# A change to a kernel

A Trainium2 kernel in Tile for eight cores. Each change is traced through the code before it is run; then its result is given, and at the end why.

## The reference

~~~python
import jax, jax.numpy as jnp
from jax import lax
import numpy as np
D_MODEL = 1024
BATCH = 1
SEQ = 512
DEPTH = 2
CHUNK = 128
SGU_GROUPS = 8
SGU_WIDTH = D_MODEL
SGU_GROUP_DIM = SGU_WIDTH // SGU_GROUPS
SB_HEADS = 8
SB_HEAD_DIM = 128
SB_WIDTH = SB_HEADS * SB_HEAD_DIM
Q_BLOCK = 128
D_FF = 4 * D_MODEL
CONV_WIDTH = 3
N_MOD = 6
EPS = 1e-6
IN_COLS = 2 * SGU_WIDTH + 3 * SB_WIDTH + 2 * D_MODEL
kernel_name = "hybrid_sgu_stickbreaking_convffn_trunk"
def _rmsnorm(x, g):
    xf = x.astype(jnp.float32)
    y = xf * lax.rsqrt(jnp.mean(xf * xf, axis=-1, keepdims=True) + EPS)
    return (y * g.astype(jnp.float32)).astype(x.dtype)
def _layernorm(x, g):
    xf = x.astype(jnp.float32)
    mu = jnp.mean(xf, axis=-1, keepdims=True)
    var = jnp.mean(jnp.square(xf - mu), axis=-1, keepdims=True)
    return ((xf - mu) * lax.rsqrt(var + EPS) * g.astype(jnp.float32)).astype(x.dtype)
def _modulate(h, shift, scale):
    return h * (1.0 + scale[:, None, :]) + shift[:, None, :]
def _chunked_sgu(u, v, g_sgu, w_spatial, b_spatial):
    b, s, _ = v.shape
    vn = _layernorm(v, g_sgu)
    vc = vn.reshape(b, s // CHUNK, CHUNK, SGU_GROUPS, SGU_GROUP_DIM)
    causal = jnp.tril(jnp.ones((CHUNK, CHUNK), dtype=bool))
    w_masked = jnp.where(causal[None], w_spatial, 0.0).astype(v.dtype)
    f = jnp.einsum('gts,bcsgd->bctgd', w_masked, vc)
    f = f + jnp.transpose(b_spatial, (1, 0)).astype(v.dtype)[None, None, :, :, None]
    return u * f.reshape(b, s, SGU_WIDTH)
def _stick_breaking_attention(q, k, v):
    b, h, s, dh = q.shape
    nb = s // Q_BLOCK
    scale = SB_HEAD_DIM ** -0.5
    qf = q.astype(jnp.float32) * scale
    kf = k.astype(jnp.float32)
    vf = v.astype(jnp.float32)
    outs = []
    for i in range(nb):
        kv_len = (i + 1) * Q_BLOCK
        qb = qf[:, :, i * Q_BLOCK:kv_len]
        z = jnp.einsum('bhqd,bhkd->bhqk', qb, kf[:, :, :kv_len])
        q_pos = i * Q_BLOCK + jnp.arange(Q_BLOCK)
        mask = jnp.arange(kv_len)[None, :] < q_pos[:, None]
        log_1m_beta = jnp.where(mask, jax.nn.log_sigmoid(-z), 0.0)
        suffix = lax.cumsum(log_1m_beta, axis=3, reverse=True)
        attn = jnp.exp(jnp.where(mask, z + suffix, -jnp.inf))
        outs.append(jnp.einsum('bhqk,bhkd->bhqd', attn, vf[:, :, :kv_len]))
    out = jnp.concatenate(outs, axis=2)
    out = jnp.transpose(out, (0, 2, 1, 3)).reshape(b, s, h * dh)
    return out.astype(v.dtype)
def _token_mixer(h, w_in, g_sgu, w_spatial, b_spatial, w_a_out, w_b_out, w_o):
    b, s, _ = h.shape
    proj = h @ w_in
    split_at = np.cumsum([SGU_WIDTH, SGU_WIDTH, SB_WIDTH, SB_WIDTH, SB_WIDTH, D_MODEL])
    u_a, v_a, q_b, k_b, v_b, gate_a, gate_b = jnp.split(proj, split_at, axis=-1)
    y_a = _chunked_sgu(jax.nn.gelu(u_a, approximate=False), jax.nn.gelu(v_a, approximate=False),
                       g_sgu, w_spatial, b_spatial) @ w_a_out
    to_heads = lambda t: jnp.transpose(t.reshape(b, s, SB_HEADS, SB_HEAD_DIM), (0, 2, 1, 3))
    y_b = _stick_breaking_attention(to_heads(q_b), to_heads(k_b), to_heads(v_b)) @ w_b_out
    merged = jax.nn.sigmoid(gate_a) * y_a + jax.nn.sigmoid(gate_b) * y_b
    return merged @ w_o
def _conv_ffn(h, w_up, conv_w, conv_b, w_down):
    s = h.shape[1]
    up = h @ w_up
    up_p = jnp.pad(up, ((0, 0), (CONV_WIDTH - 1, 0), (0, 0)))
    conv = conv_b[None, None, :]
    for kk in range(CONV_WIDTH):
        conv = conv + conv_w[kk][None, None, :] * up_p[:, kk:kk + s, :]
    a, bval = jnp.split(conv, 2, axis=-1)
    return (jax.nn.gelu(a, approximate=True) * bval) @ w_down
def setup_float32(seed: int = 0) -> dict:
    key = jax.random.key(0)
    ks = jax.random.split(key, 20)
    L, D = DEPTH, D_MODEL
    nrm = lambda k, shape, sc: jax.random.normal(k, shape, jnp.float32) * sc
    return {
        "x": nrm(ks[0], (BATCH, SEQ, D), 1.0),
        "c": nrm(ks[1], (BATCH, D), 1.0),
        "w_ada": nrm(ks[2], (L, D, N_MOD * D), 0.1 * D ** -0.5),
        "b_ada": nrm(ks[3], (L, N_MOD * D), 0.05),
        "g_pre_mix": 1.0 + nrm(ks[4], (L, D), 0.05),
        "g_post_mix": 1.0 + nrm(ks[5], (L, D), 0.05),
        "g_pre_ffn": 1.0 + nrm(ks[6], (L, D), 0.05),
        "g_post_ffn": 1.0 + nrm(ks[7], (L, D), 0.05),
        "w_in": nrm(ks[8], (L, D, IN_COLS), D ** -0.5),
        "g_sgu": 1.0 + nrm(ks[9], (L, SGU_WIDTH), 0.05),
        "w_spatial": nrm(ks[10], (L, SGU_GROUPS, CHUNK, CHUNK), CHUNK ** -0.5),
        "b_spatial": 1.0 + nrm(ks[11], (L, SGU_GROUPS, CHUNK), 0.1),
        "w_a_out": nrm(ks[12], (L, SGU_WIDTH, D), SGU_WIDTH ** -0.5),
        "w_b_out": nrm(ks[13], (L, SB_WIDTH, D), SB_WIDTH ** -0.5),
        "w_o": nrm(ks[14], (L, D, D), D ** -0.5),
        "w_up": nrm(ks[15], (L, D, 2 * D_FF), D ** -0.5),
        "conv_w": nrm(ks[16], (L, CONV_WIDTH, 2 * D_FF), CONV_WIDTH ** -0.5),
        "conv_b": nrm(ks[17], (L, 2 * D_FF), 0.02),
        "w_down": nrm(ks[18], (L, D_FF, D), D_FF ** -0.5),
    }
def reference_float32(x, c, w_ada, b_ada, g_pre_mix, g_post_mix, g_pre_ffn, g_post_ffn,
              w_in, g_sgu, w_spatial, b_spatial, w_a_out, w_b_out, w_o,
              w_up, conv_w, conv_b, w_down):
    c_act = jax.nn.silu(c)
    for l in range(DEPTH):
        mod = c_act @ w_ada[l] + b_ada[l]
        shift_m, scale_m, gate_m, shift_f, scale_f, gate_f = jnp.split(mod, N_MOD, axis=-1)
        h = _modulate(_rmsnorm(x, g_pre_mix[l]), shift_m, scale_m)
        y = _token_mixer(h, w_in[l], g_sgu[l], w_spatial[l], b_spatial[l],
                         w_a_out[l], w_b_out[l], w_o[l])
        x = x + (1.0 + gate_m)[:, None, :] * _rmsnorm(y, g_post_mix[l])
        h = _modulate(_rmsnorm(x, g_pre_ffn[l]), shift_f, scale_f)
        y = _conv_ffn(h, w_up[l], conv_w[l], conv_b[l], w_down[l])
        x = x + (1.0 + gate_f)[:, None, :] * _rmsnorm(y, g_post_ffn[l])
    return x
_drawn_inputs = setup_float32
def setup_float32(seed=0):
    import zlib
    import numpy as np
    out = dict(_drawn_inputs(seed))
    spreads = {}
    factors = {}
    for name, (base, spread) in spreads.items():
        noise = np.random.default_rng([zlib.crc32(name.encode()), seed]).standard_normal(out[name].shape)
        drawn = base * np.exp(spread * noise) if base else spread * noise
        out[name] = __import__('jax').numpy.asarray(drawn.astype(out[name].dtype))
    for name, factor in factors.items():
        out[name] = (out[name] * factor).astype(out[name].dtype)
    return out
def setup_inputs():
    return {k: jnp.asarray(v).astype(jnp.bfloat16) for k, v in setup_float32(0).items()}
def reference(**inputs):
    out = reference_float32(**{k: v.astype(jnp.float32) for k, v in inputs.items()})
    return jax.tree.map(lambda v: v.astype(jnp.bfloat16), out)
~~~

## The kernel

This version passes the check below. Parts that the changes do not touch are left out, as marked.

~~~python
from contextlib import ExitStack
import numpy as np
import ml_dtypes
import concourse.bass as bass
from concourse import mybir
C3 = ("core_a", "core_b", "hbm")
AF = mybir.ActivationFunctionType
ALU = mybir.AluOpType
BF = mybir.dt.bfloat16
F32 = mybir.dt.float32
I32 = mybir.dt.int32
EPS = 1e-6
GROUPS = [list(range(8))]
NOSYNC = mybir.DependencyInfo(mybir.DependencyClass.NoSync, mybir.DependencyReason.DATA)
SYNC = mybir.DependencyInfo(mybir.DependencyClass.Sync, mybir.DependencyReason.DATA)
def input_shard_spec():
    return {
        "w_a_out": (None, None, C3),
        "w_b_out": (None, None, C3),
        "w_o": (None, C3, None),
        "w_down": (None, C3, None),
        "w_spatial": (None, C3, None, None),
        "b_spatial": (None, C3, None),
        "g_sgu": (None, C3),
    }
# ... lines 26 to 40 left out
def kernel(tc, ins, outs):
    nc = tc.nc
    pid = nc.sync.partition_id()
    V, S, P, T = nc.vector, nc.scalar, nc.gpsimd, nc.tensor
    with (
# ... lines 46 to 48 left out
        tc.tile_pool(name="drm", bufs=1, space=bass.MemoryType.DRAM) as dp,
# ... lines 50 to 52 left out
    ):
        loads, depth, gate = [], [6], []
        def ld(out, in_):
            d = nc.sync.dma_start(out=out, in_=in_)
            if len(loads) >= depth[0]:
                tc.add_manual_dep(d.ins, loads[-depth[0]].ins.name, SYNC, reason="load depth")
            if gate:
                tc.add_manual_dep(d.ins, gate.pop().ins.name, SYNC, reason="load gate")
            loads.append(d)
            return d
        gathered = {n + str(l): xp.tile([128, 8, nt], F32, name=f"e_{n}{l}")
                    for l in range(2) for n, nt in (("a0", 2), ("a1", 4))}
        hmix, hffn, ufa, ata = ([xp.tile([128, 8, 256], BF, name=f"{n}{h}") for h in range(2)]
                                for n in ("hmix", "hffn", "ufa", "ata"))
        stall = [xp.tile([128, 8, 4], F32, name=f"sta{h}") for h in range(2)]
        rcm = [xp.tile([128, 2, 1024], BF, name=f"rcm{h}") for h in range(2)]
        oall = [dp.tile([8, 32, 1024], BF, name=f"oall{h}") for h in range(2)]
        landing = [*gathered.values(), *hmix, *hffn, *ufa, *ata, *stall, *rcm, *oall]
        cc = everything.enter_context(tc.collective(replica_groups=GROUPS, shared_outs=[t[:] for t in landing], sems=34))
        sems = iter(cc.sems)
        def exchange(out, in_, pattern, acquire, a2a=False):
            s = next(sems)
            inc = cc.remote_dma_broadcast_einops(out, in_, remote_sem=s, **{"rearrange" if a2a else "repeat": pattern})
            cc.wait_inc(s, inc, acquire=[acquire])
        ctab = nc.inline_tensor(_const_table(), name="ctab")
        cst = wp.tile([128, 128 * 8 + 16], BF, name="cst")
        crow = wp.tile([128, 8], BF, name="crow")
        ld(crow[:], ins["c"][0].rearrange("(p k) -> p k", k=8))
        ada0, ada1 = [None, None], [None, None]
        def load_ada0(l):
            ada0[l] = wp.tile([128, 8, 256], BF, name=f"ada0_{l}", tag="ada0")
            src = ins["w_ada"][l, :, 0:2048].rearrange("(p k) (r c) -> p k r c", k=8, r=8)
            ld(ada0[l][:], src[:, :, bass.ds(pid, 1), :].rearrange("p k r c -> p k (r c)"))
        def load_ada1(l):
            ada1[l] = wp.tile([128, 8, 512], BF, name=f"ada1_{l}", tag="ada1")
            src = ins["w_ada"][l, :, 2048:6144].rearrange("(p k) (r c) -> p k r c", k=8, r=8)
            for h in range(2):
                ld(ada1[l][:, 4 * h:4 * h + 4], src[:, 4 * h:4 * h + 4, bass.ds(pid, 1), :].rearrange("p k r c -> p k (r c)"))
        load_ada0(0)
        x0 = wp.tile([32, 2, 1024], BF, name="x0")
# ... lines 93 to 97 left out
        rows = wp.tile([64, 128], BF, name="rows")
        rows2 = wp.tile([128, 128], BF, name="rows2")
        cvr = wp.tile([16, 512], BF, name="cvr")
        wsp = wp.tile([128, 2, 128], BF, name="wsp")
        bsp = wp.tile([128, 2, 128], BF, name="bsp")
        nc.sync.dma_start(out=rows2[0:96, :], in_=ins["b_ada"].rearrange("l (k c) -> (l k) c", c=128))
        for v, nm, q in ((0, "g_pre_mix", nc.scalar), (1, "g_post_mix", nc.scalar), (2, "g_pre_ffn", nc.gpsimd), (3, "g_post_ffn", nc.gpsimd)):
            q.dma_start(out=rows[16 * v:16 * v + 16, :], in_=ins[nm].rearrange("l (k c) -> (l k) c", c=128))
        S.preload_act_table_set("gelu_and_others")
        kon = wp.tile([128, 2], F32, name="kon")
# ... lines 108 to 110 left out
        win = [wp.tile([128, 8, 7, 128], BF, name=f"win{l}", tag=f"win{l}") for l in range(2)]
        wao = [wp.tile([128, 8, 128], BF, name=f"wao{l}") for l in range(2)]
        wbo = [wp.tile([128, 8, 128], BF, name=f"wbo{l}") for l in range(2)]
        woo = [wp.tile([128, 1024], BF, name=f"woo{l}") for l in range(2)]
        wup = [wp.tile([128, 8, 2, 512], BF, name="wup0"), None]
        wdn = [wp.tile([128, 4, 1024], BF, name=f"wdn{l}") for l in range(2)]
        def load_win(l):
            v = ins["w_in"][l].rearrange("(k p) (s r c) -> p k s r c", p=128, s=7, r=8)
            for s in (1, 4, 0, 5, 6, 2, 3):
                ld(win[l][:, :, s], v[:, :, s, bass.ds(pid, 1), :].rearrange("p k r c -> p k (r c)"))
        def load_mix(l):
            ld(wao[l][:], ins["w_a_out"][l].rearrange("(k p) n -> p k n", p=128))
            ld(wbo[l][:], ins["w_b_out"][l].rearrange("(k p) n -> p k n", p=128))
            ld(woo[l][:], ins["w_o"][l])
        def load_ffn(l):
            if l == 1:
                wup[1] = wp.tile([128, 8, 2, 512], BF, name="wup1", tag="win0")
            v = ins["w_up"][l].rearrange("(k p) (s r c) -> p k s r c", p=128, s=2, r=8)
            for k in range(0, 8, 2):
                for s in range(2):
                    ld(wup[l][:, k:k + 2, s], v[:, k:k + 2, s, bass.ds(pid, 1), :].rearrange("p k r c -> p k (r c)"))
            for j in range(0, 4, 2):
                ld(wdn[l][:, j:j + 2], ins["w_down"][l].rearrange("(j p) n -> p j n", p=128)[:, j:j + 2])
        depth[0] = 2
        load_win(0)
        nc.sync.dma_start(out=bsp[:], in_=ins["b_spatial"].rearrange("l o t -> o l t").broadcast_to([128, 2, 128]))
        nc.sync.dma_start(out=cvr[0:12, :], in_=ins["conv_w"].rearrange("l kk (s r f) -> (l kk s) r f", s=2, r=8)[
            :, bass.ds(pid, 1)].rearrange("a r f -> a (r f)"))
        nc.sync.dma_start(out=cvr[12:16, :], in_=ins["conv_b"].rearrange("l (s r f) -> (l s) r f", s=2, r=8)[
            :, bass.ds(pid, 1)].rearrange("a r f -> a (r f)"))
        load_ada1(0)
        load_mix(0)
        load_ffn(0)
        rT = wp.tile([128, 64], F32, name="rT")
        rT2 = wp.tile([128, 98], F32, name="rT2")
        cvT = wp.tile([128, 16, 4], F32, name="cvT")
        wst = wp.tile([128, 2, 128], BF, name="wst")
        def small_first():
            pr2 = psm.tile([128, 98], F32, name="pr2", tag="ps")
            T.matmul(pr2[:], rows2[0:98, :], cst[0:98, 0:98], start=True, stop=True)
            V.tensor_copy(rT2[:], pr2[:])
            pr = psm.tile([128, 64], F32, name="pr", tag="ps")
            T.matmul(pr[:], rows[:], cst[0:64, 0:64], start=True, stop=True)
            V.tensor_copy(rT[:], pr[:])
        def small_wsp():
            pw = psm.tile([128, 2, 128], F32, name="pw", tag="ps")
            for l in range(2):
                T.matmul(pw[:, l], wsp[:, l], ident, start=True, stop=True)
            V.tensor_tensor(wst[:], pw[:], lower.unsqueeze(1).broadcast_to([128, 2, 128]), ALU.mult)
        def small_conv():
            pc = psm.tile([128, 4, 16], F32, name="pc", tag="ps")
            for j in range(4):
                T.matmul(pc[:, j], cvr[:, j * 128:j * 128 + 128], cst[0:16, 0:16], start=True, stop=True)
            V.tensor_copy(cvT[:], pc[:].rearrange("p j i -> p i j"))
        def gvec(v, l):
            return rT[:, (v * 2 + l) * 8:(v * 2 + l) * 8 + 8]
        def convw(l, kk):
            o = (l * 3 + kk) * 2
            return cvT[:, o:o + 2].rearrange("p s j -> p (s j)")
        def convb(l):
            return cvT[:, 12 + 2 * l:14 + 2 * l].rearrange("p s j -> p (s j)")
        cth = wp.tile([128, 8], F32, name="cth")
        S.activation(cth[:], crow[:], AF.Tanh, scale=0.5)
        csg = wp.tile([128, 8], F32, name="csg")
        V.tensor_scalar(csg[:], cth[:], 0.5, 0.5, ALU.mult, ALU.add)
        cact = wp.tile([128, 8], BF, name="cact")
        V.tensor_tensor(cact[:], csg[:], crow[:], ALU.mult)
        raw = {}
        def ada_send(l, piece):
            w, nt = (ada0[l], 2) if piece == 0 else (ada1[l], 4)
            name = f"a{piece}{l}"
            ps = psm.tile([128, nt], F32, name="ps_" + name, tag="ps")
            for j in range(nt):
                for k in range(8):
                    T.matmul(ps[:, j:j + 1], w[:, k, j * 128:j * 128 + 128], cact[:, k:k + 1],
                             start=k == 0, stop=k == 7)
            mine = xp.tile([128, nt], F32, name="m_" + name)
            V.tensor_copy(mine[:], ps[:])
            every = gathered[name]
            exchange(every[:], mine[:], "R p j -> S p R j", every[:])
            raw[l, piece] = every[:].rearrange("p r j -> p (r j)")
        mixA, mixB, mixG, ffnA, ffnB, ffnG = ([None, None] for _ in range(6))
        def scale_of(l, raw, off, v, name):
            t0 = wp.tile([128, 8], F32, name=name + "0")
            t1 = wp.tile([128, 8], F32, name=name)
            V.scalar_tensor_tensor(t0[:], raw[0], 1.0, rT2[:, l * 48 + off:l * 48 + off + 8], ALU.add, ALU.add)
            V.tensor_tensor(t1[:], t0[:], gvec(v, l), ALU.mult)
            return t1
        def shift_of(l, raw, off, name):
            t1 = wp.tile([128, 8], F32, name=name)
            V.tensor_tensor(t1[:], raw[0], rT2[:, l * 48 + off:l * 48 + off + 8], ALU.add)
            return t1
        def ada_first(l):
            e = raw[l, 0]
            mixB[l] = shift_of(l, [e[:, 0:8]], 0, f"mixB{l}")
            mixA[l] = scale_of(l, [e[:, 8:16]], 8, 0, f"mixA{l}")
        def ada_second(l):
            e = raw[l, 1]
            mixG[l] = scale_of(l, [e[:, 0:8]], 16, 1, f"mixG{l}")
            ffnB[l] = shift_of(l, [e[:, 8:16]], 24, f"ffnB{l}")
            ffnA[l] = scale_of(l, [e[:, 16:24]], 32, 2, f"ffnA{l}")
            ffnG[l] = scale_of(l, [e[:, 24:32]], 40, 3, f"ffnG{l}")
        xT = [wp.tile([128, 8, 2, 16], F32, name=f"xT{h}") for h in range(2)]
        ada_send(0, 0)
        px = [psm.tile([128, 8, 32], F32, name="px", tag="ps") for h in range(2)]
# ... lines 216 to 218 left out
        def rsqrt(v, n, tag):
            y = wk.tile([128, n], F32, name="ry" + tag, tag="ry" + tag)
            a = wk.tile([128, n], F32, name="ra" + tag, tag="ra" + tag)
            q = wk.tile([128, n], F32, name="rq" + tag, tag="rq" + tag)
            k3 = (5 / 16) ** (1 / 3)
            V.tensor_scalar(y[:].bitcast(I32), v[:].bitcast(I32), -0.5, float(0x5F3759DF), ALU.mult, ALU.add)
            V.scalar_tensor_tensor(a[:], y[:], -k3, y[:], ALU.mult, ALU.mult)
            V.tensor_tensor(a[:], a[:], v[:], ALU.mult)
            V.scalar_tensor_tensor(q[:], a[:], 21 / 16 / k3 ** 2, a[:], ALU.add, ALU.mult)
            V.scalar_tensor_tensor(q[:], q[:], 35 / 16 / k3, a[:], ALU.add, ALU.mult)
            V.scalar_tensor_tensor(y[:], q[:], 35 / 16, y[:], ALU.add, ALU.mult)
            return y
        def square(src):
            sq = wk.tile([128, 8, 32], BF, name="sq", tag="sq")
            S.activation(sq[:].rearrange("p k (c t) -> p k c t", c=2), src, AF.Square)
            return sq
        def mean_sq(sq):
            ps = psm.tile([128, 32], F32, name="pms", tag="ps")
            for k in range(8):
                T.matmul(ps[:], oned, sq[:, k], start=k == 0, stop=False)
            T.matmul(ps[:], epsb, neg1[0:2, 0:32], start=False, stop=True)
            return ps
        def bk(vec):
            return vec[:].unsqueeze(2).broadcast_to([128, 8, 32])
        def bt(r):
            return r[:].unsqueeze(1).broadcast_to([128, 8, 32])
        def flat(t):
            return t[:].rearrange("p k c t -> p k (c t)")
        hsend = [xp.tile([128, 8, 32], BF, name=f"hs{h}") for h in range(2)]
        stin = [xp.tile([128, 4], F32, name=f"sti{h}") for h in range(2)]
        ufs = [xp.tile([128, 256], BF, name=f"ufs{h}") for h in range(2)]
        ats = [xp.tile([128, 256], BF, name=f"ats{h}") for h in range(2)]
        pts = [xp.tile([128, 2, 1024], BF, name=f"pts{h}") for h in range(2)]
        kT = [wp.tile([128, 512], BF, name=f"kT{l}") for l in range(2)]
        vb = [wp.tile([128, 4, 128], BF, name=f"vb{l}") for l in range(2)]
        halo = [wp.tile([128, 8, 2], F32, name=f"halo{l}") for l in range(2)]
        def section(w, h, out):
            for k in range(8):
                T.matmul(out, w(k), hmix[h][:, k], start=k == 0, stop=k == 7)
        table = [""]
        def use_table(name):
            if table[0] != name:
                table[0] = name
                if name == "nle":
                    S.preload_act_table_set("natural_log_exp_and_others")
        class Half:
            def __init__(self, l, h):
                self.l, self.h = l, h
            def ag(self, dst, src, pattern):
                out = dst[:].rearrange("p k (r t) -> p k r t", r=8) if "k" in pattern else dst[:]
                exchange(out, src[:], pattern, dst[:])
            def a2a(self, dst, src):
                exchange(dst[:], src[:], "R (S t) c f -> S (R t) c f", dst[:], a2a=True)
            def N0(self):
                h = self.h
                self.sq = square(px[h][:].rearrange("p k (t c) -> p k c t", c=2))
                V.tensor_copy(xT[h][:], px[h][:].rearrange("p k (t c) -> p k c t", c=2))
                r = rsqrt(mean_sq(self.sq), 32, "n")
                self.xa = wk.tile([128, 8, 32], F32, name="xa", tag="xa")
                V.tensor_tensor(self.xa[:], flat(xT[h]), bt(r), ALU.mult)
            def N00(self):
                self.times(bk(mixA[0]), mixB[0], hmix)
            def times(self, factor, B, dst):
                h, xa = self.h, self.xa
                V.tensor_tensor(xa[:], xa[:], factor, ALU.mult)
                V.tensor_tensor(hsend[h][:].rearrange("p k (t c) -> p k c t", c=2),
                                xa[:].rearrange("p k (c t) -> p k c t", c=2),
                                B[:].unsqueeze(2).unsqueeze(3).broadcast_to([128, 8, 2, 16]), ALU.add)
                self.ag(dst[h], hsend[h], "R p k t -> S p k R t")
            def N1(self):
                self.ms = mean_sq(self.sq)
            def N2(self):
                self.times(bt(rsqrt(self.ms, 32, "n")), mixB[self.l], hmix)
            def WvP(self):
                h, W = self.h, win[self.l]
                self.pv = []
                for c in range(2):
                    pv = psm.tile([128, 2, 128], F32, name="pv", tag="ps")
                    for k in range(8):
                        T.matmul(pv[:], hmix[h][:, k, c * 128:c * 128 + 128], W[:, k, 1:5:3], start=k == 0, stop=k == 7)
                    self.pv.append(pv)
            def WvE(self):
                l, h = self.l, self.h
                use_table("gelu")
                vg = self.vg = wk.tile([128, 2, 128], F32, name="vg", tag="vg")
                jk = wk.tile([128, 128], BF, name="jk", tag="jk", bufs=1)
                for c in range(2):
                    pv = self.pv[c]
                    S.activation(vg[:, c], pv[:, 0], AF.Gelu, accum_out=stin[h][:, 2 * c:2 * c + 1])
                    V.tensor_copy(vb[l][:, 2 * h + c], pv[:, 1])
                    V.scalar_tensor_tensor(jk[:], vg[:, c], 1.0, vg[:, c], ALU.mult, ALU.mult,
                                           accum_out=stin[h][:, 2 * c + 1:2 * c + 2])
                self.ag(stall[h], stin[h], "R p f -> S p R f")
            def WuP(self):
                W = win[self.l]
                self.pu = psm.tile([128, 256], F32, name="pu", tag="ps")
                section(lambda k: W[:, k, 0], self.h, self.pu[:])
            def WuE(self):
                use_table("gelu")
                ug = self.ug = wk.tile([128, 256], BF, name="ug", tag="ug")
                S.activation(ug[:], self.pu[:], AF.Gelu)
            def WgP(self, g):
                W = win[self.l]
                if g == 0:
                    self.pg = []
                self.pg.append(psm.tile([128, 256], F32, name="pg", tag="ps"))
                section(lambda k: W[:, k, 5 + g], self.h, self.pg[g][:])
            def WgE(self):
                use_table("gelu")
                th = self.th = wk.tile([128, 2, 256], F32, name="th", tag="th")
                for g in range(2):
                    S.activation(th[:, g], self.pg[g][:], AF.Tanh, scale=0.5)
            def Wg0(self):
                self.WgP(0)
            def Wg1(self):
                self.WgP(1)
            def Wv(self):
                self.WvP()
                self.WvE()
            def Wu(self):
                self.WuP()
                self.WuE()
            def Wg(self):
                self.WgP(0)
                self.WgP(1)
                self.WgE()
            def Wqk(self):
                l, W, h = self.l, win[self.l], self.h
                pq = psm.tile([128, 256], F32, name="pq", tag="ps")
                pk = psm.tile([128, 256], F32, name="pk", tag="ps")
                qT = self.qT = wk.tile([128, 256], BF, name="qT", tag="qT")
                section(lambda k: W[:, k, 2], h, pq[:])
                section(lambda k: W[:, k, 3], h, pk[:])
                S.activation(qT[:], pq[:], AF.Copy, scale=128.0 ** -0.5)
                V.tensor_copy(kT[l][:, 256 * h:256 * h + 256], pk[:])
            def LNs(self):
                h, vg = self.h, self.vg
                ss = wk.tile([128, 2, 2], F32, name="ss", tag="ss")
                V.tensor_reduce(ss[:].rearrange("p a b -> p (a b)"), stall[h][:].rearrange("p r f -> p f r"),
                                axis=mybir.AxisListType.X, op=ALU.add)
                mu = wk.tile([128, 2], F32, name="mu", tag="mu")
                V.tensor_scalar(mu[:], ss[:, :, 0], 1.0 / 1024, None, ALU.mult)
                m2 = wk.tile([128, 2], F32, name="m2", tag="m2")
                V.tensor_tensor(m2[:], mu[:], mu[:], ALU.mult)
                var = wk.tile([128, 2], F32, name="var", tag="var")
                V.scalar_tensor_tensor(var[:], ss[:, :, 1], 1.0 / 1024, m2[:], ALU.mult, ALU.subtract)
                V.tensor_scalar(var[:], var[:], EPS, EPS, ALU.add, ALU.max)
                rs = wk.tile([128, 2], F32, name="rs", tag="rs")
                P.tensor_tensor(rs[:], var[:], kon[:], ALU.pow)
                vn = self.vn = wk.tile([128, 2, 128], BF, name="vn", tag="vn")
                for c in range(2):
                    V.tensor_scalar(vn[:, c], vg[:, c], mu[:, c:c + 1], rs[:, c:c + 1], ALU.subtract, ALU.mult)
            def LNf(self):
                l, h, vn = self.l, self.h, self.vn
                pf = psm.tile([128, 2, 128], F32, name="pf", tag="ps")
                for c in range(2):
                    T.matmul(pf[:, c], vn[:, c], wst[:, l], start=True, stop=True)
                ff = wk.tile([128, 2, 128], BF, name="ff", tag="ff")
                V.scalar_tensor_tensor(ff[:], pf[:], rT2[:, 96 + l:97 + l],
                                       bsp[:, l].unsqueeze(1).broadcast_to([128, 2, 128]), ALU.mult, ALU.add)
                V.tensor_tensor(ufs[h][:], ff[:].rearrange("p a b -> p (a b)"), self.ug[:], ALU.mult)
                self.ag(ufa[h], ufs[h], "R p f -> S p R f")
            def Z1(self):
# ... lines 382 to 393 left out
                for gi, g in order:
                    n = sum(slot[j][2] for j in g)
                    z = self.pz[gi] = psm.tile([128, n], F32, name=f"z{gi}", tag="ps")
                    for j in g:
                        _, o, w = slot[j]
                        T.matmul(z[:, o:o + w], kT[l][:, j * 128:j * 128 + 128], self.qT[:, qlo[j]:256],
                                 start=j == g[0], stop=False, skip_group_check=True)
                self.order = order
            def Z1e(self):
                h, slot, order = self.h, self.slot, self.order
                use_table("nle")
                zcs = {}
                for gi, g in order:
                    n = sum(slot[j][2] for j in g)
                    zc = zcs[gi] = wk.tile([128, n], F32, name="zc", tag=f"zc{gi}")
                    V.tensor_scalar(zc[:], self.pz[gi][:], 30.0, None, ALU.min)
                    S.activation(zc[:], zc[:], AF.Exp)
                    S.activation(zc[:], zc[:], AF.Ln, bias=1.0)
                for gi, g in order:
                    n = sum(slot[j][2] for j in g)
                    sp = self.spl[gi] = wk.tile([128, n], BF, name="sp", tag=f"sp{gi}")
                    V.tensor_tensor(sp[:], zcs[gi][:], self.pz[gi][:], ALU.max)
                    for j in g:
                        if j >= 2 * h:
                            o = slot[j][1]
                            V.tensor_tensor(sp[:, o:o + 128], sp[:, o:o + 128], m01, ALU.mult)
            def Z2(self):
# ... lines 421 to 423 left out
                for gi, g in reversed(list(enumerate(self.groups))):
# ... lines 425 to 438 left out
                    at = self.att[gi] = wk.tile([128, n], BF, name="at", tag=f"at{gi}")
                    S.activation(at[:], z[:], AF.Exp)
            def Z3(self):
                l, h, nb, slot, qlo = self.l, self.h, self.nb, self.slot, self.qlo
                pav = psm.tile([128, 256], F32, name="pav", tag="ps")
                for j in range(nb):
                    gi, o, w = slot[j]
                    T.matmul(pav[:, qlo[j]:256], vb[l][:, j], self.att[gi][:, o:o + w],
                             start=j == 0, stop=j == nb - 1, skip_group_check=True)
                S.activation(ats[h][:], pav[:], AF.Copy)
                self.ag(ata[h], ats[h], "R p f -> S p R f")
            def Y(self):
                l, h, th = self.l, self.h, self.th
                for g, (w, act) in enumerate(((wao[l], ufa[h]), (wbo[l], ata[h]))):
                    py = psm.tile([128, 256], F32, name="py", tag="ps")
                    for r in range(8):
                        T.matmul(py[:], w[:, r], act[:, r], start=r == 0, stop=r == 7)
                    V.scalar_tensor_tensor(th[:, g], th[:, g], 1.0, py[:], ALU.add, ALU.mult)
                mg = self.mg = wk.tile([128, 256], BF, name="mg", tag="mg")
                V.tensor_tensor(mg[:], th[:, 0], th[:, 1], ALU.add)
            def partials(self, mms, scale, dst, on_act):
                h = self.h
                for c in range(2):
                    for n in range(2):
                        pp = psm.tile([128, 512], F32, name="pp", tag="ps")
                        last = mms(pp, c, n)
                        if c == 0 and n == 0:
                            self.first_pp = last
                        o = pts[h][:, c, n * 512:n * 512 + 512]
                        if 2 * c + n in on_act:
                            S.activation(o, pp[:], AF.Copy, scale=scale)
                        else:
                            V.tensor_scalar(o, pp[:], scale, None, ALU.mult)
                self.a2a(dst[h], pts[h])
            def WO(self):
                mgv = self.mg[:].rearrange("p (i c) -> p c i", c=2)
                self.partials(lambda pp, c, n: T.matmul(pp[:], mgv[:, c], woo[self.l][:, n * 512:n * 512 + 512], start=True, stop=True),
                              0.5, rcm, (0, 1, 2))
            def R0(self, recv, G):
                yp = psm.tile([128, 8, 2, 16], F32, name="yp", tag="ps")
                for k in range(8):
                    for c in range(2):
                        T.matmul(yp[:, k, c], recv[:, c, k * 128:k * 128 + 128], s16, start=True, stop=True)
                self.sqy = square(yp[:])
                yg = self.yg = wk.tile([128, 8, 32], F32, name="yg", tag="yg")
                V.tensor_tensor(yg[:], flat(yp), bk(G), ALU.mult)
            def R1p(self):
                self.ms = mean_sq(self.sqy)
            def R1d(self, A):
                h, yg = self.h, self.yg
                r = rsqrt(self.ms, 32, "n")
                V.tensor_tensor(yg[:], yg[:], bt(r), ALU.mult)
                V.tensor_tensor(flat(xT[h]), flat(xT[h]), yg[:], ALU.add)
                if A is not None:
                    sq = square(xT[h][:])
                    xa = wk.tile([128, 8, 32], F32, name="xa", tag="xa")
                    P.tensor_tensor(xa[:], flat(xT[h]), bk(A), ALU.mult)
                    return sq, xa
            def M0(self):
                self.R0(rcm[self.h], mixG[self.l])
            def M1p(self):
                self.R1p()
            def M1d(self):
                self.sq, self.xa = self.R1d(ffnA[self.l])
            def M2p(self):
                self.ms = mean_sq(self.sq)
            def M2d(self):
                self.times(bt(rsqrt(self.ms, 32, "n")), ffnB[self.l], hffn)
            def corr0(self):
                l = self.l
                corr = self.corr = wk.tile([128, 8, 2], F32, name="corr", tag="corr")
                cw = wk.tile([128, 8], F32, name="cw", tag="cw")
                V.tensor_tensor(corr[:, :, 1], convw(l, 0), halo[l][:, :, 1], ALU.mult)
                V.tensor_tensor(cw[:], convw(l, 1), halo[l][:, :, 1], ALU.mult)
                V.tensor_tensor(corr[:, :, 0], convw(l, 0), halo[l][:, :, 0], ALU.mult)
                V.tensor_tensor(corr[:, :, 0], corr[:, :, 0], cw[:], ALU.add)
            def up(self, j, s):
                l, h = self.l, self.h
                i = s * 4 + j
                pu = psm.tile([128, 256], F32, name="pup", tag="ps")
                for k in range(8):
                    T.matmul(pu[:], wup[l][:, k, s, j * 128:j * 128 + 128], hffn[h][:, k], start=k == 0, stop=k == 7)
                return pu, i, convw(l, 0)[:, i:i + 1], convw(l, 1)[:, i:i + 1], convw(l, 2)[:, i:i + 1], convb(l)[:, i:i + 1]
            def seam(self, i, y, u):
                if self.h == 0:
                    V.tensor_copy(halo[self.l][:, i], u[:, 254:256])
                else:
                    V.tensor_tensor(y[:, 0:2], y[:, 0:2], self.corr[:, i], ALU.add)
            def Ua(self, j):
                use_table("apx")
                if j == 0:
                    self.act = wk.tile([128, 4, 256], BF, name="act", tag="act")
                    if self.h == 1:
                        self.corr0()
                u, i, w0, w1, w2, wb = self.up(j, 0)
                y = self.y0 = wk.tile([128, 256], F32, name="cy0", tag="cy0")
                S.activation(y[:], u[:], AF.Identity, bias=wb, scale=w2)
                V.scalar_tensor_tensor(y[:, 1:256], u[:, 0:255], w1, y[:, 1:256], ALU.mult, ALU.add)
                V.scalar_tensor_tensor(y[:, 2:256], u[:, 0:254], w0, y[:, 2:256], ALU.mult, ALU.add)
                self.seam(i, y, u)
            def Ub(self, j):
                use_table("apx")
                u, i, w0, w1, w2, wb = self.up(j, 1)
                y = wk.tile([128, 256], F32, name="cy1", tag="cy1")
                t1 = wk.tile([128, 256], F32, name="ct1", tag="ct1")
                ga = wk.tile([128, 256], BF, name="ga", tag="ga")
# ... lines 545 to 549 left out
                P.tensor_tensor(y[:, 1:256], y[:, 1:256], t1[:, 1:256], ALU.add)
                self.y1, self.ga, self.j = y, ga, j
            def Um(self):
                V.tensor_tensor(self.act[:, self.j], self.ga[:], self.y1[:], ALU.mult)
            def D(self):
                av = self.act[:].rearrange("p j (i c) -> p j c i", c=2)
                def mms(pp, c, n):
                    for j in range(4):
                        m = T.matmul(pp[:], av[:, j, c], wdn[self.l][:, j, n * 512:n * 512 + 512], start=j == 0, stop=j == 3)
                    return m
                self.partials(mms, 1.0, rcm, (0, 2))
            def F0(self):
                self.R0(rcm[self.h], ffnG[self.l])
            def F1p(self):
                self.R1p()
            def F1d(self):
                out = self.R1d(None if self.l == 1 else mixA[1])
                if out is not None:
                    nxt = a2 if self.h == 0 else b2
                    nxt.sq, nxt.xa = out
            def O(self):
                h = self.h
                xo = wk.tile([128, 8, 32], BF, name="xo", tag="xo")
                V.tensor_copy(xo[:].rearrange("p k (t c) -> p k c t", c=2), xT[h][:])
                orow = xp.tile([32, 1024], BF, name=f"orow{h}")
                for n in range(2):
                    po = psm.tile([32, 512], F32, name="po", tag="ps")
# ... lines 577 to 586 left out
        def step(half, name):
            if name[0] == "U" and name[-1].isdigit():
                if name[1] in "ab":
                    getattr(half, name[:2])(int(name[2]))
                else:
                    half.Ua(int(name[1]))
                    half.Ub(int(name[1]))
            else:
                getattr(half, name)()
        def run(steps, la, lb):
            for st in steps.split():
                who, name = st.split(".")
                if who in "ab":
                    step(la if who == "a" else lb, name)
                elif who in "AB":
                    step(a2 if who == "A" else b2, name)
                else:
                    extra[name]()
        def loads1():
            load_ada0(1)
            load_ada1(1)
            load_win(1)
            load_mix(1)
# ... lines 610 to 620 left out
        run("a.N0 x.ada0f a.N00 b.N0 b.N00 x.wsp a.Wv a.Wu a.Wg a.LNs a.Wqk b.WuP a.LNf a.Z1 a.Z1e b.WvP a.Z2 b.Wg0 a.Z3 b.Wg1 "
            "b.WvE b.WuE b.WgE b.Wqk b.LNs a.Y b.Z1 a.WO x.ada0s x.conv b.LNf b.Z1e x.ada0d b.Z2 b.Z3 x.loads1 a.M0 a.M1p a.M1d b.Y b.WO a.M2p a.M2d "
            "x.ffn1 b.M0 b.M1p b.M1d a.U0 b.M2p a.Um a.U1 b.M2d a.Um a.U2 a.Um a.U3 a.Um x.ada1s b.U0 a.D b.Um b.U1 x.ada1d b.Um "
            "a.F0 a.F1p b.U2 a.F1d b.Um A.N1 b.U3 A.N2 b.Um b.D", a, b)
        run("A.Wv A.Wu b.F0 b.F1p A.Wg b.F1d A.LNs A.Wqk B.N1 A.LNf A.Z1 B.N2 A.Z1e A.Z2 A.Z3 B.WvP B.WuP B.WvE B.WuE B.Wg A.Y B.LNs B.Wqk A.WO B.LNf B.Z1 B.Z1e B.Z2 "
            "A.M0 A.M1p A.M1d B.Z3 A.M2p A.M2d B.Y B.WO "
            "B.M0 B.M1p B.M1d A.U0 B.M2p A.Um A.U1 B.M2d A.Um A.U2 A.Um A.U3 A.Um B.U0 A.D B.Um B.U1 B.Um "
            "A.F0 A.F1p B.U2 A.F1d B.Um A.O B.U3 B.Um B.D B.F0 B.F1p B.F1d B.O", a, b)
~~~

## The check

Each version is built for the chip and then run in the instruction-level simulator with its race detector on. The run must end, and the outputs must be finite and agree with the reference within bounds. A version can fail by a data race, a semaphore race, a deadlock, NaN or inf, wrong values, a read of memory that it has not written, or a refusal by the build. The simulator fills memory that was never written with NaN and refuses most reads of bytes that still belong to an earlier tile. Tile gives a tile its slot at its first write; tiles of one tag take their slots in the order in which the code first writes them, while other ready work may be reordered; a deadlock over slots is found when the kernel is built.

## Change 1, to the kernel above

~~~diff
--- before.py
+++ after.py
@@ -117,10 +117,13 @@
         def load_win(l):
             v = ins["w_in"][l].rearrange("(k p) (s r c) -> p k s r c", p=128, s=7, r=8)
             for s in (1, 4, 0, 5, 6, 2, 3):
-                ld(win[l][:, :, s], v[:, :, s, bass.ds(pid, 1), :].rearrange("p k r c -> p k (r c)"))
+                for k in ((0, 8),) if l == 0 else ((0, 4), (4, 8)):
+                    ks = slice(*k)
+                    ld(win[l][:, ks, s], v[:, ks, s, bass.ds(pid, 1), :].rearrange("p k r c -> p k (r c)"))
         def load_mix(l):
-            ld(wao[l][:], ins["w_a_out"][l].rearrange("(k p) n -> p k n", p=128))
-            ld(wbo[l][:], ins["w_b_out"][l].rearrange("(k p) n -> p k n", p=128))
+            for w, nm in ((wao, "w_a_out"), (wbo, "w_b_out")):
+                for k in (slice(0, 4), slice(4, 8)):
+                    ld(w[l][:, k], ins[nm][l].rearrange("(k p) n -> p k n", p=128)[:, k])
             ld(woo[l][:], ins["w_o"][l])
         def load_ffn(l):
             if l == 1:
@@ -132,15 +135,6 @@
             for j in range(0, 4, 2):
                 ld(wdn[l][:, j:j + 2], ins["w_down"][l].rearrange("(j p) n -> p j n", p=128)[:, j:j + 2])
         depth[0] = 2
-        load_win(0)
-        nc.sync.dma_start(out=bsp[:], in_=ins["b_spatial"].rearrange("l o t -> o l t").broadcast_to([128, 2, 128]))
-        nc.sync.dma_start(out=cvr[0:12, :], in_=ins["conv_w"].rearrange("l kk (s r f) -> (l kk s) r f", s=2, r=8)[
-            :, bass.ds(pid, 1)].rearrange("a r f -> a (r f)"))
-        nc.sync.dma_start(out=cvr[12:16, :], in_=ins["conv_b"].rearrange("l (s r f) -> (l s) r f", s=2, r=8)[
-            :, bass.ds(pid, 1)].rearrange("a r f -> a (r f)"))
-        load_ada1(0)
-        load_mix(0)
-        load_ffn(0)
         rT = wp.tile([128, 64], F32, name="rT")
         rT2 = wp.tile([128, 98], F32, name="rT2")
         cvT = wp.tile([128, 16, 4], F32, name="cvT")
@@ -175,7 +169,7 @@
         V.tensor_scalar(csg[:], cth[:], 0.5, 0.5, ALU.mult, ALU.add)
         cact = wp.tile([128, 8], BF, name="cact")
         V.tensor_tensor(cact[:], csg[:], crow[:], ALU.mult)
-        raw = {}
+        raw, started = {}, []
         def ada_send(l, piece):
             w, nt = (ada0[l], 2) if piece == 0 else (ada1[l], 4)
             name = f"a{piece}{l}"
@@ -185,7 +179,7 @@
                     T.matmul(ps[:, j:j + 1], w[:, k, j * 128:j * 128 + 128], cact[:, k:k + 1],
                              start=k == 0, stop=k == 7)
             mine = xp.tile([128, nt], F32, name="m_" + name)
-            V.tensor_copy(mine[:], ps[:])
+            started.append(V.tensor_copy(mine[:], ps[:]))
             every = gathered[name]
             exchange(every[:], mine[:], "R p j -> S p R j", every[:])
             raw[l, piece] = every[:].rearrange("p r j -> p (r j)")
@@ -212,6 +206,16 @@
             ffnG[l] = scale_of(l, [e[:, 24:32]], 40, 3, f"ffnG{l}")
         xT = [wp.tile([128, 8, 2, 16], F32, name=f"xT{h}") for h in range(2)]
         ada_send(0, 0)
+        gate.append(started[0])
+        load_win(0)
+        nc.sync.dma_start(out=bsp[:], in_=ins["b_spatial"].rearrange("l o t -> o l t").broadcast_to([128, 2, 128]))
+        nc.sync.dma_start(out=cvr[0:12, :], in_=ins["conv_w"].rearrange("l kk (s r f) -> (l kk s) r f", s=2, r=8)[
+            :, bass.ds(pid, 1)].rearrange("a r f -> a (r f)"))
+        nc.sync.dma_start(out=cvr[12:16, :], in_=ins["conv_b"].rearrange("l (s r f) -> (l s) r f", s=2, r=8)[
+            :, bass.ds(pid, 1)].rearrange("a r f -> a (r f)"))
+        load_ada1(0)
+        load_mix(0)
+        load_ffn(0)
         px = [psm.tile([128, 8, 32], F32, name="px", tag="ps") for h in range(2)]
         for h in range(2):
             for k in range(8):
@@ -261,6 +265,9 @@
                 table[0] = name
                 if name == "nle":
                     S.preload_act_table_set("natural_log_exp_and_others")
+        taps = [wp.tile([128, 256], F32, name=f"tap{i}") for i in range(2)]
+        for t in taps:
+            P.memset(t[:, 0:1], 0.0)
         class Half:
             def __init__(self, l, h):
                 self.l, self.h = l, h
@@ -399,20 +406,22 @@
                         T.matmul(z[:, o:o + w], kT[l][:, j * 128:j * 128 + 128], self.qT[:, qlo[j]:256],
                                  start=j == g[0], stop=False, skip_group_check=True)
                 self.order = order
+            def Z1m(self):
+                self.zc = {}
+                for gi, g in self.order:
+                    zc = self.zc[gi] = wk.tile([128, sum(self.slot[j][2] for j in g)], F32, name="zc", tag=f"zc{gi}")
+                    V.tensor_scalar(zc[:], self.pz[gi][:], 30.0, None, ALU.min)
             def Z1e(self):
-                h, slot, order = self.h, self.slot, self.order
                 use_table("nle")
-                zcs = {}
-                for gi, g in order:
-                    n = sum(slot[j][2] for j in g)
-                    zc = zcs[gi] = wk.tile([128, n], F32, name="zc", tag=f"zc{gi}")
-                    V.tensor_scalar(zc[:], self.pz[gi][:], 30.0, None, ALU.min)
+                for gi, g in self.order:
+                    zc = self.zc[gi]
                     S.activation(zc[:], zc[:], AF.Exp)
                     S.activation(zc[:], zc[:], AF.Ln, bias=1.0)
-                for gi, g in order:
-                    n = sum(slot[j][2] for j in g)
-                    sp = self.spl[gi] = wk.tile([128, n], BF, name="sp", tag=f"sp{gi}")
-                    V.tensor_tensor(sp[:], zcs[gi][:], self.pz[gi][:], ALU.max)
+            def Z1x(self):
+                h, slot = self.h, self.slot
+                for gi, g in self.order:
+                    sp = self.spl[gi] = wk.tile([128, sum(slot[j][2] for j in g)], BF, name="sp", tag=f"sp{gi}")
+                    V.tensor_tensor(sp[:], self.zc[gi][:], self.pz[gi][:], ALU.max)
                     for j in g:
                         if j >= 2 * h:
                             o = slot[j][1]
@@ -447,33 +456,36 @@
                              start=j == 0, stop=j == nb - 1, skip_group_check=True)
                 S.activation(ats[h][:], pav[:], AF.Copy)
                 self.ag(ata[h], ats[h], "R p f -> S p R f")
+            def Yg(self, g, w, act):
+                py = psm.tile([128, 256], F32, name="py", tag="ps")
+                for r in range(8):
+                    T.matmul(py[:], w[:, r], act[:, r], start=r == 0, stop=r == 7)
+                V.scalar_tensor_tensor(self.th[:, g], self.th[:, g], 1.0, py[:], ALU.add, ALU.mult)
+            def Y0(self):
+                self.Yg(0, wao[self.l], ufa[self.h])
+            def Y1(self):
+                self.Yg(1, wbo[self.l], ata[self.h])
+                mg = self.mg = wk.tile([128, 256], BF, name="mg", tag="mg")
+                V.tensor_tensor(mg[:], self.th[:, 0], self.th[:, 1], ALU.add)
             def Y(self):
-                l, h, th = self.l, self.h, self.th
-                for g, (w, act) in enumerate(((wao[l], ufa[h]), (wbo[l], ata[h]))):
-                    py = psm.tile([128, 256], F32, name="py", tag="ps")
-                    for r in range(8):
-                        T.matmul(py[:], w[:, r], act[:, r], start=r == 0, stop=r == 7)
-                    V.scalar_tensor_tensor(th[:, g], th[:, g], 1.0, py[:], ALU.add, ALU.mult)
-                mg = self.mg = wk.tile([128, 256], BF, name="mg", tag="mg")
-                V.tensor_tensor(mg[:], th[:, 0], th[:, 1], ALU.add)
-            def partials(self, mms, scale, dst, on_act):
+                self.Y0()
+                self.Y1()
+            def evac(self, pps, scale, on_act):
                 h = self.h
-                for c in range(2):
-                    for n in range(2):
-                        pp = psm.tile([128, 512], F32, name="pp", tag="ps")
-                        last = mms(pp, c, n)
-                        if c == 0 and n == 0:
-                            self.first_pp = last
-                        o = pts[h][:, c, n * 512:n * 512 + 512]
-                        if 2 * c + n in on_act:
-                            S.activation(o, pp[:], AF.Copy, scale=scale)
-                        else:
-                            V.tensor_scalar(o, pp[:], scale, None, ALU.mult)
-                self.a2a(dst[h], pts[h])
+                for i, pp in enumerate(pps):
+                    o = pts[h][:, i // 2, (i % 2) * 512:(i % 2) * 512 + 512]
+                    if i in on_act:
+                        S.activation(o, pp[:], AF.Copy, scale=scale)
+                    else:
+                        V.tensor_scalar(o, pp[:], scale, None, ALU.mult)
+                self.a2a(rcm[h], pts[h])
             def WO(self):
                 mgv = self.mg[:].rearrange("p (i c) -> p c i", c=2)
-                self.partials(lambda pp, c, n: T.matmul(pp[:], mgv[:, c], woo[self.l][:, n * 512:n * 512 + 512], start=True, stop=True),
-                              0.5, rcm, (0, 1, 2))
+                pps = [psm.tile([128, 512], F32, name="pp", tag="ps") for _ in range(4)]
+                for i, pp in enumerate(pps):
+                    n = i % 2
+                    T.matmul(pp[:], mgv[:, i // 2], woo[self.l][:, n * 512:n * 512 + 512], start=True, stop=True)
+                self.evac(pps, 0.5, (0, 2))
             def R0(self, recv, G):
                 yp = psm.tile([128, 8, 2, 16], F32, name="yp", tag="ps")
                 for k in range(8):
@@ -517,7 +529,7 @@
                 i = s * 4 + j
                 pu = psm.tile([128, 256], F32, name="pup", tag="ps")
                 for k in range(8):
-                    T.matmul(pu[:], wup[l][:, k, s, j * 128:j * 128 + 128], hffn[h][:, k], start=k == 0, stop=k == 7)
+                    self.last_up = T.matmul(pu[:], wup[l][:, k, s, j * 128:j * 128 + 128], hffn[h][:, k], start=k == 0, stop=k == 7)
                 return pu, i, convw(l, 0)[:, i:i + 1], convw(l, 1)[:, i:i + 1], convw(l, 2)[:, i:i + 1], convb(l)[:, i:i + 1]
             def seam(self, i, y, u):
                 if self.h == 0:
@@ -540,24 +552,30 @@
                 use_table("apx")
                 u, i, w0, w1, w2, wb = self.up(j, 1)
                 y = wk.tile([128, 256], F32, name="cy1", tag="cy1")
-                t1 = wk.tile([128, 256], F32, name="ct1", tag="ct1")
+                yb = wk.tile([128, 256], BF, name="cyb", tag="cyb")
+                t1 = taps[j % 2]
                 ga = wk.tile([128, 256], BF, name="ga", tag="ga")
                 S.activation(y[:], u[:], AF.Identity, bias=wb, scale=w2)
                 S.activation(t1[:, 1:256], u[:, 0:255], AF.Copy, scale=w1)
                 S.activation(ga[:], self.y0[:], AF.Gelu_apprx_tanh)
                 V.scalar_tensor_tensor(y[:, 2:256], u[:, 0:254], w0, y[:, 2:256], ALU.mult, ALU.add)
                 self.seam(i, y, u)
-                P.tensor_tensor(y[:, 1:256], y[:, 1:256], t1[:, 1:256], ALU.add)
-                self.y1, self.ga, self.j = y, ga, j
+                P.tensor_tensor(yb[:], y[:], t1[:], ALU.add)
+                self.y1, self.ga, self.j = yb, ga, j
             def Um(self):
                 V.tensor_tensor(self.act[:, self.j], self.ga[:], self.y1[:], ALU.mult)
-            def D(self):
+            def down(self, j):
                 av = self.act[:].rearrange("p j (i c) -> p j c i", c=2)
-                def mms(pp, c, n):
-                    for j in range(4):
-                        m = T.matmul(pp[:], av[:, j, c], wdn[self.l][:, j, n * 512:n * 512 + 512], start=j == 0, stop=j == 3)
-                    return m
-                self.partials(mms, 1.0, rcm, (0, 2))
+                for i, pp in enumerate(self.pps):
+                    n = i % 2
+                    T.matmul(pp[:], av[:, j, i // 2], wdn[self.l][:, j, n * 512:n * 512 + 512], start=j == 0, stop=j == 3)
+            def D0(self):
+                self.pps = [psm.tile([128, 512], F32, name="pp", tag="ps") for _ in range(4)]
+                for j in range(3):
+                    self.down(j)
+            def D1(self):
+                self.down(3)
+                self.evac(self.pps, 1.0, (0, 2))
             def F0(self):
                 self.R0(rcm[self.h], ffnG[self.l])
             def F1p(self):
@@ -603,6 +621,7 @@
                 else:
                     extra[name]()
         def loads1():
+            gate.append(a.last_up)
             load_ada0(1)
             load_ada1(1)
             load_win(1)
@@ -618,11 +637,11 @@
             "ada1s": lambda: (ada_send(1, 0), ada_send(1, 1)),
             "ada1d": lambda: (ada_first(1), ada_second(1)),
         }
-        run("a.N0 x.ada0f a.N00 b.N0 b.N00 x.wsp a.Wv a.Wu a.Wg a.LNs a.Wqk b.WuP a.LNf a.Z1 a.Z1e b.WvP a.Z2 b.Wg0 a.Z3 b.Wg1 "
-            "b.WvE b.WuE b.WgE b.Wqk b.LNs a.Y b.Z1 a.WO x.ada0s x.conv b.LNf b.Z1e x.ada0d b.Z2 b.Z3 x.loads1 a.M0 a.M1p a.M1d b.Y b.WO a.M2p a.M2d "
-            "x.ffn1 b.M0 b.M1p b.M1d a.U0 b.M2p a.Um a.U1 b.M2d a.Um a.U2 a.Um a.U3 a.Um x.ada1s b.U0 a.D b.Um b.U1 x.ada1d b.Um "
-            "a.F0 a.F1p b.U2 a.F1d b.Um A.N1 b.U3 A.N2 b.Um b.D", a, b)
-        run("A.Wv A.Wu b.F0 b.F1p A.Wg b.F1d A.LNs A.Wqk B.N1 A.LNf A.Z1 B.N2 A.Z1e A.Z2 A.Z3 B.WvP B.WuP B.WvE B.WuE B.Wg A.Y B.LNs B.Wqk A.WO B.LNf B.Z1 B.Z1e B.Z2 "
-            "A.M0 A.M1p A.M1d B.Z3 A.M2p A.M2d B.Y B.WO "
-            "B.M0 B.M1p B.M1d A.U0 B.M2p A.Um A.U1 B.M2d A.Um A.U2 A.Um A.U3 A.Um B.U0 A.D B.Um B.U1 B.Um "
-            "A.F0 A.F1p B.U2 A.F1d B.Um A.O B.U3 B.Um B.D B.F0 B.F1p B.F1d B.O", a, b)
+        run("a.N0 x.ada0f a.N00 b.N0 b.N00 x.wsp a.Wv a.Wu a.Wg a.LNs a.Wqk b.WuP a.LNf a.Z1 a.Z1m a.Z1e a.Z1x b.WvP a.Z2 b.Wg0 a.Z3 b.Wg1 "
+            "b.WvE b.WuE b.WgE b.Wqk x.ada0s b.Z1 a.Y b.Z1m a.WO b.Z1e b.LNs b.Z1x x.conv b.LNf x.ada0d a.M0 a.M1p b.Z2 a.M1d b.Z3 b.Y0 a.M2p a.M2d b.Y1 b.WO "
+            "a.Ua0 x.loads1 x.ffn1 a.Ub0 a.Ua1 a.Um b.M0 b.M1p b.M1d a.Ub1 a.Ua2 a.Um a.Ub2 b.M2p b.M2d a.Ua3 a.Um a.Ub3 a.D0 a.Um a.D1 x.ada1s "
+            "b.Ua0 b.Ub0 b.Ua1 b.Um x.ada1d a.F0 a.F1p a.F1d b.Ub1 b.Ua2 b.Um b.Ub2 A.N1 A.N2 b.Ua3 b.Um b.Ub3 b.D0 b.Um b.D1", a, b)
+        run("A.Wv A.Wu b.F0 b.F1p b.F1d A.Wg A.LNs A.Wqk A.Z1 A.Z1m A.Z1e A.LNf B.N1 A.Z1x B.N2 A.Z2 A.Z3 "
+            "B.WvP B.WvE B.WuP A.Y B.WuE B.Wg0 A.WO B.Wg1 B.WgE B.LNs B.Wqk B.Z1 B.Z1m B.Z1e A.M0 A.M1p B.Z1x B.LNf A.M1d B.Z2 B.Z3 B.Y0 A.M2p A.M2d B.Y1 B.WO "
+            "A.Ua0 A.Ub0 A.Ua1 A.Um B.M0 B.M1p B.M1d A.Ub1 A.Ua2 A.Um A.Ub2 B.M2p B.M2d A.Ua3 A.Um A.Ub3 A.D0 A.Um A.D1 "
+            "B.Ua0 B.Ub0 B.Ua1 B.Um A.F0 A.F1p A.F1d B.Ub1 B.Ua2 B.Um B.Ub2 A.O B.Ua3 B.Um B.Ub3 B.D0 B.Um B.D1 B.F0 B.F1p B.F1d B.O", a, b)
~~~

### Trace

1. Hunks in order.
- `load_win`: layer 1 splits each of 7 loads into k 0:4 and 4:8; tile `win1`.
- `load_mix`: `wao`, `wbo` each loaded in two halves.
- The layer-0 loads (`win0`, `bsp`, `cvr`, `ada1`, mix, ffn) move to after `ada_send(0, 0)`; the first gets `gate.append(started[0])`.
- `started` collects the DVE copies in `ada_send`.
- `taps`: two `wp` tiles [128,256] F32, column 0 zeroed by GpSimd.
- `Z1e` splits into `Z1m`, `Z1e`, `Z1x` (tags `zc*`, `sp*`, PSUM `pz`).
- `Y` splits into `Y0`/`Y1`; `partials` becomes `evac`; `WO` and `D0`/`D1` hold four `pp` PSUM tiles at once.
- `up` records `last_up`; `first_pp` disappears.
- `Ub`: `t1` comes from `taps`, the sum goes to BF `yb` over all 256 columns.
- `loads1` gated on `a.last_up`; both schedules rewritten.

2. Does the first gate close a cycle? `gate.append(started[0])` makes the first `win0` load wait for `V.tensor_copy(mine[:], ps[:])`. That copy needs matmuls over `ada0[0]` and `cact`, which need the `ada0` and `crow` loads, both issued earlier on the sync queue, and DVE's `csg`, `cact`. None needs `win0`, `bsp`, `cvr`, `ada1` or `wup0`. `if gate: ... gate.pop()` consumes the entry once. The depth chain points only backwards (`loads[-2]`). No cycle.

3. Do the moved loads still precede their readers in the code? `ada1[0]` is read by `x.ada0s`, `cvr` by `x.conv`, `bsp` by `LNf`, `win0` by `Wv`; all are reached only through `run`. `rows2` loads were not moved. `ada_send(0,0)` reads `ada0[0]`, loaded much earlier, and `cact`. Every read follows its write.

4. Split loads: `v[:, ks, s, bass.ds(pid,1), :]` with ks=0:4 gives [128,4,1,128] to [128,4,128], matching `win[1][:, 0:4, s]`; 4:8 gives the rest. `...rearrange("(k p) n -> p k n")[:, k]` with slices gives [128,4,128] against `w[l][:, k]`. All eight k blocks are covered for each.

5. Second gate: `a.last_up` must exist at `x.loads1`. The string runs `b.WO a.Ua0 x.loads1 x.ffn1`; `Ua(0)` calls `up`, which sets `last_up` on instance a. `wup1` takes tag `win0`, so it waits for all `win0` readers; the last is `b.Wqk` (with `b.Wg1` before it), well earlier. `ada0_1` waits for `ada_send(0,0)`, `ada1_1` for `x.ada0s`, both earlier. `a.Ua0` itself needs `wup[0]`, `hffn`, and the conv tables, none loaded by `loads1`. The wait is satisfiable.

6. `first_pp` is removed and no printed line reads it. The old printed code also never appends to `gate`; part of the `extra` table is left out, so a reader there cannot be excluded, and the verdict does not rest on it.

7. `Ub` taps. Who writes column 0? `P.memset(t[:, 0:1], 0.0)` once per tap; ACT writes only `t1[:, 1:256]`. `P.tensor_tensor(yb[:], y[:], t1[:], ALU.add)` reads 256 columns: column 0 from the memset, 1..255 from ACT. `y` is fully written by the Identity activation, and 0:2 corrected by `seam` when h=1. So `yb[:,0]=y[:,0]+0`, equal to the old result where column 0 was left alone. Trips: j=0 tap0, j=1 tap1, j=2 tap0 again. Is ACT's j=2 write ordered after GpSimd's j=0 read? Both name the same tile, so the write-after-read dependency is tracked. Operands are all SBUF, legal for GpSimd. Rounding the product's operand to bf16 adds about one bf16 rounding before an already bf16 `act`, which is small.

8. U pipeline by hand: `Ua0 Ub0 Ua1 Um Ub1 Ua2 Um Ub2 Ua3 Um Ub3 D0 Um D1`. Does `Ua1` overwrite `self.y0` before `Ub0` uses it? `Ub0` is earlier. The first `Um` sees j=0 from `Ub0`; the second j=1; the third, after `Ua3`, still j=2 as `Ub3` is later; the fourth j=3. `D0` consumes act 0,1,2, all written; `D1` consumes 3 after the fourth `Um`. The same order is used for a, b, A, B. `step` parses "Ua0" through `name[:2]`, `int(name[2])`; "Um", "D0", "Y1" go through `getattr`.

9. PSUM accumulation in `down`: j is now outermost, four groups open at once. Would one group's start clear another's? The Trainium skill's PSUM page says the first matmul clears has-written bits over one 2 KiB bank in the written quadrants. Each `pp` is [128,512] F32, 2048 bytes, its own bank; start at j=0, stop at j=3 in each. They do not meet.

10. PSUM slots: the pool's `bufs` is left out. Live tiles in code order: at `a.WO`, b's `pz`. For h=1 widths are 256,256,256,128 = 896 columns, two banks at the least, so 2 + 4 = 6. At D0: `pup` tiles are already consumed, 4. At `A.WO` in layer 1: `B.Wg0` holds one, 1+4 = 5. The passing order holds at `b.Wg1`: `pu` 1, `pv` 2, `pg` 2 = 5. Eight banks exist and "ps" is the only printed tag; six fits eight. Do the six include a release that needs a later allocation? `WO`'s tiles are freed by `evac`, needing only `mg`; b's `pz` is freed by `Z2`, later. With eight slots no cycle forms; with five it would, but the count is not printed.

11. `Z1m/Z1e/Z1x`: `self.zc` is written in `Z1m`, activated in place in `Z1e`, maximised with `pz` in `Z1x`, and all precede `Z2`. In the b sequence `b.Z1 a.Y b.Z1m a.WO b.Z1e b.LNs b.Z1x ... b.Z2`, no other `Z1m` intervenes, so the `zc` slots are not contended. `self.spl` was assigned by item before as well; its creation lies in left-out lines of `Z1`/`__init__`. Bias 1.0 and tables are unchanged; no gelu falls between `b.Z1e` and `b.Z2`.

12. New order, producers: `x.ada0d` precedes `a.M0` (needs `mixG[0]`); `x.ada1d` precedes `a.F1d` (needs `mixA[1]`); `x.conv` precedes `a.Ua0`; `b.LNf` precedes `b.Y0`; `b.WgE` precedes it too. Layer 1: `A.LNf` follows `A.LNs`, precedes `A.Y`; `B.N2` precedes `B.WvP`; `B.LNf` precedes `B.Y0`; `A.Ub3` precedes `B.Ua0`, so `corr0` finds all eight `halo` columns. `b.D1` ends the first run, `b.F0` is in the second.

13. Rotating scratch: `sq` and `xa` from `a.F1d` last to `A.N1` and `A.N2`, with only U steps of b before `A.N1`. From `a.M1d` to `a.M2d` stand `b.Z2 b.Z3 b.Y0`, none using them. `yg` from `a.M0` is consumed at `a.M1d`, and from `b.M0` at `b.M1d`. The `th` tiles of a and b overlap, as the old order also required. Among `sq`, `xa` and `yg`, no tile is written ahead of a release that stands later in the code.

14. Cross-core landing buffers. May a remote `D1` overwrite `rcm[a]` before `a.M0` read it here? The remote `D1` needs `hffn` pieces from this core, which come from `M2d`, which follows `R0`'s reads of all of `rcm`. `hmix[a]` for layer 1 needs the remote `F0`, which needs this core's `D1`, hence its `Y1`, `Wg`, `Wqk`. `stall` and `ufa` close by the same data chain. Semaphores: 4 ada exchanges plus 7 per half and layer, 28, is 32; `sems=34` covers them.

15. `evac` indices: i=0..3 map to c=i//2, n=i%2, destination columns (i%2)*512, the same as before; scale 0.5 and 1.0 kept; `rcm[h]` is the old `dst[h]`. Space: two taps add 2 KiB, `cyb` 512 bytes a buffer, `ct1` loses 1 KiB a buffer; growth is small.

16. Weighing: no printed line gives a fault. The riskiest new access is the full-width GpSimd read of `t1`, closed by the memset of column 0 with ACT's 1:256 write. What remains open is the PSUM slot count at `a.WO` and the unprinted `extra` entries. The forecast is a pass.

Verdict before the run: it passes the check (chance of passing: 84 in 100).

### Result

The version passed the check.

## Why change 1 passed

A near version gave wrong values:

~~~text
AssertionError: relative error 4.769172e-01 > 2e-2
assert 0.47691722613189036 < 0.02
~~~

From that version to this one:

~~~diff
--- before.py
+++ after.py
@@ -562,5 +562,5 @@
                 self.seam(i, y, u)
                 P.tensor_tensor(yb[:], y[:], t1[:], ALU.add)
-                self.y1, self.ga, self.j = y, ga, j
+                self.y1, self.ga, self.j = yb, ga, j
             def Um(self):
                 V.tensor_tensor(self.act[:, self.j], self.ga[:], self.y1[:], ALU.mult)
~~~

The easiest place to break was the handoff in `Ub`. Previously GpSimd added the middle tap in place, so `self.y1` could keep pointing at `y`. Now the sum goes to a new tile, `P.tensor_tensor(yb[:], y[:], t1[:], ALU.add)`, and `y` is left without it. `y` then holds only the `w2` term and bias, the `w0` term and the `seam` correction. The line that keeps the result right is `self.y1, self.ga, self.j = yb, ga, j`, because `Um` multiplies `self.ga` by whatever `self.y1` names.

The near version differs only there: it stores `y`. Columns 1 to 255 of the second FFN half then lack `w1 * u[t-1]`. All the bytes are written, ordered and finite, so the run ends with a relative error of 0.4769 against a bound of 0.02. The rule comes from the code: a consumer must name the tile that the last add wrote.

The wider add is sound as well. `P.memset(t[:, 0:1], 0.0)` supplies column 0 of each tap, and ScalarE writes `t1[:, 1:256]`. Column 0 of `yb` is therefore `y` plus zero, and Tile orders the reuse of each tap because the same tile is named.

On a chip. No chip run of this version is shown, and a pass in the simulator leaves that open.

The trace in hindsight. The forecast was right. Step 7 decided it by following the sum into `yb`; step 8 traced `self.y0` and `self.j`, but no step quoted the reassignment of `self.y1`.

Three statements are false. Step 11 places the creation of `self.spl` in "left-out lines of `Z1`/`__init__`"; `__init__` is printed whole and sets only `self.l` and `self.h`, which leaves `Z1`. Step 13: "From `a.M1d` to `a.M2d` stand `b.Z2 b.Z3 b.Y0`"; in layer 0 `b.Z2` stands before `a.M1d`, leaving `b.Z3 b.Y0 a.M2p`. Step 10: "with five it would" deadlock; each `WO` matmul has `start=True, stop=True`, so the first `pp` can be evacuated and freed before the fourth is first written.

Steps 6, 10 and 11 leaned on left-out lines. Step 14 counted only the 32 exchanges that are printed; the two `oall` landing tiles and the left-out lines of `O` may add to them. The pass settles that the unseen slot count and the unprinted steps suffice.

To carry over. When an in-place update becomes a write to a new tile, check that every later consumer, here through `self.y1`, names the new tile, and that each newly read column has a writer.
